# A change to a kernel

A Trainium2 kernel in Tile. Each change is traced through the code before it is run; then its result is given, and at the end why.

## The inputs

From the reference program:

~~~python
D_MODEL = 1024
BATCH = 1
SEQ = 2048
DEPTH = 1
D_MIX = D_MODEL
A_HEAD_DIM = 64
A_HEADS = (D_MIX // 2) // A_HEAD_DIM
A_WIDTH = A_HEADS * A_HEAD_DIM
DILATED_PATTERNS = ((128, 1), (512, 4), (2048, 16))
BLOCK = 128
B_HEADS = 8
QK_NOPE_DIM = 64
QK_ROPE_DIM = 32
V_HEAD_DIM = (D_MIX - A_WIDTH) // B_HEADS
B_WIDTH = B_HEADS * V_HEAD_DIM
Q_LORA_RANK = 256
KV_LORA_RANK = 128
ROPE_THETA = 10000.0
REL_BUCKETS = 32
REL_MAX_DISTANCE = 2048
EPS = 1e-6
IN_SPLITS = (A_WIDTH, A_WIDTH, A_WIDTH, A_WIDTH,
             Q_LORA_RANK, KV_LORA_RANK, QK_ROPE_DIM, B_WIDTH)
IN_COLS = sum(IN_SPLITS)
kernel_name = "hybrid_dilated_swa_mla_gated"
_drawn_inputs = setup_inputs
def setup_inputs(seed: int = 0) -> dict:
    key = jax.random.key(seed)
    ks = jax.random.split(key, 18)
    f32 = jnp.float32
    def nrm(k, shape, scale):
        return jax.random.normal(k, shape, f32) * scale
    def gain(k, shape):
        return 1.0 + 0.05 * jax.random.normal(k, shape, f32)
    x = jax.random.normal(ks[0], (BATCH, SEQ, D_MODEL), f32)
    offsets = jax.random.randint(ks[1], (BATCH, 1), 0, 1024, dtype=jnp.int32)
    positions = (jnp.arange(SEQ, dtype=jnp.int32)[None, :] + offsets).astype(jnp.int32)
    return {
        "x": x,
        "positions": positions,
        "rel_bias": nrm(ks[2], (REL_BUCKETS, A_HEADS), 0.1),
        "norm_gain": gain(ks[3], (DEPTH, D_MODEL)),
        "w_in": nrm(ks[4], (DEPTH, D_MODEL, IN_COLS), D_MODEL ** -0.5),
        "a_q_gain": gain(ks[5], (DEPTH, A_HEAD_DIM)),
        "a_k_gain": gain(ks[6], (DEPTH, A_HEAD_DIM)),
        "q_c_gain": gain(ks[7], (DEPTH, Q_LORA_RANK)),
        "w_uq": nrm(ks[8], (DEPTH, Q_LORA_RANK, B_HEADS * (QK_NOPE_DIM + QK_ROPE_DIM)), Q_LORA_RANK ** -0.5),
        "kv_c_gain": gain(ks[9], (DEPTH, KV_LORA_RANK)),
        "w_ukv": nrm(ks[10], (DEPTH, KV_LORA_RANK, B_HEADS * (QK_NOPE_DIM + V_HEAD_DIM)), KV_LORA_RANK ** -0.5),
        "qn_gain": gain(ks[11], (DEPTH, QK_NOPE_DIM)),
        "qr_gain": gain(ks[12], (DEPTH, QK_ROPE_DIM)),
        "kn_gain": gain(ks[13], (DEPTH, QK_NOPE_DIM)),
        "kr_gain": gain(ks[14], (DEPTH, QK_ROPE_DIM)),
        "w_out": nrm(ks[15], (DEPTH, D_MIX, D_MODEL), D_MIX ** -0.5),
    }
def setup_inputs(seed=0):
    import zlib
    import numpy as np
    out = dict(_drawn_inputs(seed))
    spreads = {}
    factors = {'rel_bias': 8.0,
     'norm_gain': 8.0,
     'a_q_gain': 8.0,
     'a_k_gain': 8.0,
     'q_c_gain': 8.0,
     'kv_c_gain': 8.0,
     'qn_gain': 8.0,
     'qr_gain': 8.0,
     'kn_gain': 8.0,
     'kr_gain': 8.0}
    for name, (base, spread) in spreads.items():
        noise = np.random.default_rng([zlib.crc32(name.encode()), seed]).standard_normal(out[name].shape)
        drawn = base * np.exp(spread * noise) if base else spread * noise
        out[name] = __import__('jax').numpy.asarray(drawn.astype(out[name].dtype))
    for name, factor in factors.items():
        out[name] = (out[name] * factor).astype(out[name].dtype)
    return out
~~~

## The kernel

This version passes the check below. Parts that the changes do not touch are left out, as marked.

~~~python
from contextlib import ExitStack
import numpy as np
import concourse.bass as bass
import concourse.tile as tile
from concourse import mybir
from concourse._compat import with_exitstack
import concourse._compat as _compat
def _warn_once_fixed(msg, *args, **kwargs):
    kwargs.pop("level", None)
    pass
_compat.warn_once_per_call_stack = _warn_once_fixed
_compat.log.warn_once_per_call_stack = _warn_once_fixed
try:
    import concourse.bass as _b
    _b.log.warn_once_per_call_stack = _warn_once_fixed
except Exception:
    pass
F32 = mybir.dt.float32
F32R = mybir.dt.float32r
I32 = mybir.dt.int32
AF = mybir.ActivationFunctionType
OP = mybir.AluOpType
AX = mybir.AxisListType
S = 2048
D = 1024
NB = 16
EPS = 1e-6
NEG = -1e30
TWO_PI_PARTS = (6.28125, 0.00193023681640625, 5.066394805908203e-06, 3.958120942115784e-09,
                1.0231815394945443e-11)
NP = 15
LEAD = 4
EVD = 1
PVD = 2
LAG = 18
B3 = (1,)
# ... lines 37 to 47 stand in the diff
    def __init__(self):
        self.live = []
    def add(self, stages):
        self.live.append(list(stages))
    def tick(self):
        for u in self.live:
            u.pop(0)()
        self.live = [u for u in self.live if u]
    def drain(self):
        while self.live:
            self.tick()
def weave(a, b):
    n, m = len(a), len(b)
    i = j = 0
    while i < n or j < m:
        if j >= m or (i < n and i * m <= j * n):
            a[i]()
            i += 1
        else:
            b[j]()
            j += 1
def f32(ap):
    return ap.bitcast(F32)
@with_exitstack
def hybrid_kernel(ctx: ExitStack, tc: tile.TileContext, x, positions, rel_bias, norm_gain, w_in,
                  a_q_gain, a_k_gain, q_c_gain, w_uq, kv_c_gain, w_ukv, qn_gain, qr_gain,
                  kn_gain, kr_gain, w_out, cmat, ctri, conehot, cinv, out, dbg=None):
    nc = tc.nc
    pe, dve, act, pool, sp = nc.tensor, nc.vector, nc.scalar, nc.gpsimd, nc.sync
    PSUM = bass.MemoryType.PSUM
    DRAM = bass.MemoryType.DRAM
    xv = x[0].rearrange("(b p) d -> p b d", p=128)
    yv = out[0].rearrange("(b p) d -> p b d", p=128)
    w_in = w_in[0].rearrange("(t p) n -> p t n", p=128)
    w_uq = w_uq[0].rearrange("(t p) n -> p t n", p=128)
    w_ukv = w_ukv[0]
    w_out = w_out[0].rearrange("(t p) n -> p t n", p=128)
    cp = ctx.enter_context(tc.tile_pool(name="consts", bufs=1))
    dr = ctx.enter_context(tc.tile_pool(name="dram", bufs=1, space=DRAM))
    qT = dr.tile([2, 4, 128, S], F32, name="qT")
    kT = dr.tile([2, 4, 128, S], F32, name="kT")
# ... lines 89 to 95 stand in the diff
    biasD = dr.tile([8, 128, 640], F32, name="biasD")
    CM = cp.tile([128, 272], F32, name="CM")
    sp.dma_start(CM, cmat)
    ident = CM[:, 0:128]
    D8, R8 = CM[:, 128:136], CM[:, 136:152]
    D32, R32 = CM[:, 152:184], CM[:, 184:188]
    D8b, R8b = CM[:, 188:196], CM[:, 196:212]
    D32b, R32b = CM[:, 212:244], CM[:, 244:248]
    CNT = CM[:, 248:251]
    mhalf = CM[:, 252:272]
    def rstd_pow(dst, src, n):
        pool.tensor_tensor(dst, src, mhalf[:, 0:n], op=OP.pow)
    def bcast_rows(ap, n):
        return bass.AP(tensor=ap.tensor, offset=ap.offset, ap=[[0, 128], [1, n]])
    ST = {n: ExitStack() for n in ("p1", "pz", "ps1", "psz", "pp", "pas", "pa2", "pb0", "pb2", "po1", "po2", "pss", "pso", "psx")}
    def pool_of(n, side, space=None):
        kw = dict(space=space) if space else {}
        return ST[n].enter_context(tc.tile_pool(name=n, bufs=1, side=side, reuse_waits="tile", **kw))
    PZ = pool_of("pz", "right")
    psZ = pool_of("psz", "right", PSUM)
    P1 = pool_of("p1", "left")
    psA = pool_of("ps1", "left", PSUM)
    def xtile(shape, dt=F32):
        return P1.tile(shape, dt, name="xt", tag="xt", bufs=3)
    mm_n = [0]
    def mm_tile():
        mm_n[0] += 1
        if mm_n[0] % 3:
            return psZ.tile([128, 512], F32, name="mz", bufs=2)
        return psA.tile([128, 512], F32, name="mm", bufs=1)
    def tp_tile():
        return psA.tile([128, 4, 128], F32, name="tp", bufs=3)
    deferred = []
    ends = []
    def store(dst, src):
        deferred.append((clock[0] + 1, dst, src))
    def flush(always=False):
        while deferred and (always or deferred[0][0] <= clock[0]):
            _, dst, src = deferred.pop(0)
            act.dma_start(dst, src)
    clock = [0]
    ng = cp.tile([128, 8], F32, name="ng")
    hTh, hTl = {}, {}
    XT, RST = {}, {}
    def x_load(b):
        XT[b] = xtile([128, D])
        sp.dma_start(XT[b], xv[:, b, :])
    def junk_tile():
        return P1.tile([128, 512], mybir.dt.bfloat16, name="junk", bufs=1)
    def h0(b):
        st = P1.tile([128, 4], F32, name="hst", bufs=3)
        for u in range(2):
            act.activation(junk_tile(), XT[b][:, 512 * u:512 * u + 512], AF.Square, accum_out=st[:, 2 * u:2 * u + 1])
        dve.tensor_tensor(st[:, 1:2], st[:, 0:1], st[:, 2:3], op=OP.add)
        dve.tensor_scalar(st[:, 1:2], st[:, 1:2], 1.0 / D, EPS, op0=OP.mult, op1=OP.add)
        rstd_pow(st[:, 2:3], st[:, 1:2], 1)
        RST[b] = st
    def h1(b):
        dve.tensor_scalar(XT[b], XT[b], RST[b][:, 2:3], None, op0=OP.mult)
    def h2(b):
# ... lines 156 to 159 left out
        for u in range(2):
# ... lines 161 to 166 left out
            act.activation(dh, tp, AF.Copy)
# ... lines 168 to 182 left out
    def w_load(n):
# ... lines 184 to 189 left out
        sp.dma_start(r[:, :, :n0], w_in[:, s, c0:c0 + n0])
        if n1:
            sp.dma_start(r[:, :, n0:n0 + n1], w_in[:, s, c1:c1 + n1])
    def w_split(n):
# ... lines 194 to 201 left out
        r = WRAW.pop(n)
        for j in range(2):
            k = 2 * u + j
            wh = WH[key][:, k, :w]
            act.activation(wh, r[:, j, :w], AF.Copy, scale=ng[:, k:k + 1])
            dve.scalar_tensor_tensor(WL[key][:, k, :w], r[:, j, :w], ng[:, k:k + 1], f32(wh),
                                     op0=OP.mult, op1=OP.subtract)
        w_load(n + 2)
    sp.dma_start(ng, norm_gain.rearrange("o (k p) -> p (o k)", p=128))
# ... lines 211 to 215 left out
    pos_i = P1.tile([NB, 128], I32, name="pos_i")
    sp.dma_start(pos_i, positions.rearrange("o (b p) -> (o b) p", p=128))
    invf = P1.tile([128, 16], F32, name="invf")
    sp.dma_start(invf, bcast_rows(cinv, 16))
    gains = {}
    for nm, ap, n in (("qr", qr_gain, 32), ("kr", kr_gain, 32)):
        gains[nm] = P1.tile([128, n], F32, name="g_" + nm)
        sp.dma_start(gains[nm], bcast_rows(ap, n))
    ugain = P1.tile([128, 3], F32, name="ugain")
    sp.dma_start(ugain[:, 0:2], q_c_gain.rearrange("o (k p) -> p (o k)", p=128))
    sp.dma_start(ugain[:, 2:3], kv_c_gain.rearrange("o (k p) -> p (o k)", p=128))
    gcol = P1.tile([128, 6], F32, name="gcol")
    dve.memset(gcol, 1.0)
    for i, ap in enumerate((a_q_gain, a_k_gain, qn_gain, kn_gain)):
        src = bass.AP(tensor=ap.tensor, offset=ap.offset, ap=[[1, 64], [1, 1]])
        sp.dma_start(gcol[0:64, i:i + 1], src)
        if i < 2:
            sp.dma_start(gcol[64:128, i:i + 1], src)
# ... lines 234 to 237 left out
    dve.scalar_tensor_tensor(gcol[:, 4:5], gcol[:, 0:1], 0.125, gcol[:, 1:2], op0=OP.mult, op1=OP.mult)
# ... lines 239 to 242 left out
    def rope_tables():
        a = xtile([128, 4, NB, 16])
        ti = xtile([128, NB, 16], I32)
        pf = P1.tile([128, NB], F32, name="pf")
        pt = P1.tile([NB, 128], F32, name="pt")
        dve.tensor_copy(pt, pos_i)
        tp = tp_tile()[:, 0, :NB]
        pe.transpose(tp, pt, ident[0:NB, 0:NB])
        dve.tensor_copy(pf, tp)
        ang, t1, t2, t3 = (a[:, i] for i in range(4))
        dve.tensor_tensor(ang, pf[:, :, None].to_broadcast([128, NB, 16]),
                          invf[:, None, :].to_broadcast([128, NB, 16]), op=OP.mult)
        dve.tensor_scalar(ti, ang, 0.15915494309189535, None, op0=OP.mult)
        dve.tensor_copy(t1, ti)
        for part in TWO_PI_PARTS:
            dve.scalar_tensor_tensor(ang, t1, -part, ang, op0=OP.mult, op1=OP.add)
        for cmp_op, lim, add in ((OP.is_gt, 3.1415927410125732, -6.283185307179586),
                                 (OP.is_lt, -3.1415927410125732, 6.283185307179586)):
            dve.tensor_scalar(t1, ang, lim, add, op0=cmp_op, op1=OP.mult)
            dve.tensor_add(ang, ang, t1)
        dve.tensor_scalar(ang, ang, 3.1415925, -3.1415925, op0=OP.min, op1=OP.max)
        for nm in "cs":
            tabs[nm] = P1.tile([128, NB, 16], F32, name="tab_" + nm)
# ... lines 266 to 268 left out
        dve.tensor_scalar(tabs["c"], t3, -2.0, 1.0, op0=OP.mult, op1=OP.add)
    uqh = P1.tile([128, 2, 768], F32R, name="uqh")
    uql = P1.tile([128, 2, 768], F32R, name="uql")
    ukh = P1.tile([128, 1024], F32R, name="ukh")
    ukl = P1.tile([128, 1024], F32R, name="ukl")
    def up_weights(u):
# ... lines 275 to 279 left out
        sp.dma_start(r, src)
        g = ugain[:, u:u + 1]
        act.activation(hi, r, AF.Copy, scale=g)
        dve.scalar_tensor_tensor(lo, r, g, f32(hi), op0=OP.mult, op1=OP.subtract)
    relm = P1.tile([33, 8], F32, name="relm")
    def bias_setup():
        dve.memset(relm, NEG)
        sp.dma_start(relm[0:32, :], rel_bias)
    OH = {}
    def bias_oh(i):
        OH[i] = xtile([33, 512])
        sp.dma_start(OH[i], conehot[:, i * 512:(i + 1) * 512])
    def bias_mm(i):
        p = tp_tile().rearrange("p a b -> p (a b)")
        pe.matmul(p[0:8, :], relm, OH[i], start=True, stop=True)
        st = xtile([8, 512])
        act.activation(st, p[0:8, :], AF.Copy)
        store(BV[i], st)
    def bias_rows(i):
        n = 256 if i < 2 else 128
        bv, bd = BV[:], biasD[:]
        sp.dma_start(bass.AP(tensor=bd.tensor, offset=bd.offset + 256 * i, ap=[[81920, 8], [640, 128], [1, n]]),
                     bass.AP(tensor=bv.tensor, offset=bv.offset + 4096 * i + 127, ap=[[512, 8], [-1, 128], [1, n]]))
    cT = P1.tile([128, 8, 3, 128], F32, name="cT")
    krr = P1.tile([128, 8, 32], F32, name="krr")
# ... lines 305 to 313 left out
    def v_hi(nh, src):
        v = P1.tile([128, 5, 2, 64], F32R, name="vst", bufs=2)[:, :nh]
        src = src.rearrange("p (h d) -> p h d", d=64)
        act.activation(v[:, :, 0, :], src, AF.Copy)
        return v, src
    def v_lo(v, src, b, h0_):
        dve.tensor_sub(v[:, :, 1, :], src, f32(v[:, :, 0, :]))
        store(vA[h0_:h0_ + v.shape[1]].rearrange("h (b p) d -> p b h d", p=128)[:, b],
              f32(v.rearrange("p h u d -> p h (u d)")))
    def qraw_tile():
        return P1.tile([128, 256], F32, name="qraw", bufs=5)
    def unit_g0(key, b):
        st = {}
        def s1():
            ps = PS[key, b]
            m = st["m"] = P1.tile([128, 4], F32, name="cst", bufs=3)
            raw = st["raw"] = qraw_tile()
            act.activation(raw, ps[:, :256], AF.Copy)
            st["v"] = v_hi(1, ps[:, 256:320])
            act.activation(junk_tile()[:, :256], raw, AF.Square, accum_out=m[:, 0:1])
        def s2():
            m = st["m"]
            v_lo(*st["v"], b, 0)
            dve.tensor_scalar(m[:, 1:2], m[:, 0:1], 1.0 / 256, EPS, op0=OP.mult, op1=OP.add)
            rstd_pow(m[:, 2:3], m[:, 1:2], 1)
        def s3():
            dve.tensor_scalar(st["raw"], st["raw"], st["m"][:, 2:3], None, op0=OP.mult)
        def s4():
# ... lines 342 to 344 left out
            act.activation(cT[:, b % 8, 0:2, :], tp[:, 0:2, :], AF.Copy)
        return [lambda: mm_tok(key, 320, b), s1, s2, s3, s4]
    def unit_g1(key, b):
        st = {}
        def s1():
            ps = PS[key, b]
            m = st["m"] = P1.tile([128, 8], F32, name="cst1", bufs=3)
            raw = st["raw"] = qraw_tile()
            act.activation(raw[:, :160], ps[:, :160], AF.Copy)
# ... lines 354 to 356 left out
        def s2():
            m = st["m"]
            v_lo(*st["v"], b, 1)
            dve.tensor_tensor(m[:, 2:4], m[:, 0:2], CNT[:, 1:3], op=OP.mult)
            dve.tensor_scalar(m[:, 2:4], m[:, 2:4], EPS, None, op0=OP.add)
            rstd_pow(m[:, 4:6], m[:, 2:4], 2)
        def s3():
            raw, m = st["raw"], st["m"]
            dve.tensor_scalar(raw[:, :128], raw[:, :128], m[:, 4:5], None, op0=OP.mult)
            kr = raw[:, 128:160]
            dve.scalar_tensor_tensor(kr, kr, m[:, 5:6], gains["kr"], op0=OP.mult, op1=OP.mult)
            for i, nm in enumerate("cs"):
                pool.tensor_tensor(raw[:, 160 + 32 * i:192 + 32 * i].rearrange("p (u f) -> p u f", u=2),
                                   kr.rearrange("p (u f) -> p u f", u=2),
                                   tabs[nm][:, b, None, :].to_broadcast([128, 2, 16]), op=OP.mult)
            pool.tensor_tensor(krr[:, b % 8, 0:16], raw[:, 160:176], raw[:, 208:224], op=OP.subtract)
            pool.tensor_tensor(krr[:, b % 8, 16:32], raw[:, 192:208], raw[:, 176:192], op=OP.add)
        def s4():
            tp = tp_tile()
            pe.transpose(tp[:, 0, :], st["raw"][:, 0:128], ident)
            act.activation(cT[:, b % 8, 2, :], tp[:, 0, :], AF.Copy)
        return [lambda: mm_tok(key, 288, b), s1, s2, s3, s4]
    def unit_g2(key, b):
        st = {}
# ... lines 381 to 383 left out
    def unit_qk(key, b, p0, isq):
        st = {}
        def s1():
            raw = st["raw"] = qraw_tile().rearrange("p (h d) -> p h d", d=64)
            sq = st["sq"] = P1.tile([128, 4, 64], F32, name="sq", bufs=2)
            act.activation(raw, PS[key, b][:, :256].rearrange("p (h d) -> p h d", d=64), AF.Copy)
            act.activation(sq, raw, AF.Square)
        def s2():
            m = st["m"] = P1.tile([128, 12], F32, name="qst", bufs=3)
            dve.tensor_reduce(m[:, 0:4], st["sq"], axis=AX.X, op=OP.add)
            dve.tensor_scalar(m[:, 4:8], m[:, 0:4], 1.0 / 64, EPS, op0=OP.mult, op1=OP.add)
            rstd_pow(m[:, 8:12], m[:, 4:8], 4)
        def s3():
            dve.tensor_tensor(st["raw"], st["raw"], st["m"][:, 8:12, None].to_broadcast([128, 4, 64]), op=OP.mult)
        def s4():
            tp = st["tp"] = tp_tile()
# ... lines 400 to 403 left out
            t = P1.tile([128, 2, 2, 128], F32R, name="qst_", bufs=2)
            if isq:
                act.activation(t[:, :, 0, :], tp[:, 0:2, :], AF.Copy, scale=gAcol)
                ends.append(lambda: dve.scalar_tensor_tensor(
                    t[:, :, 1, :], tp[:, 0:2, :], gAcol, f32(t[:, :, 0, :]), op0=OP.mult, op1=OP.subtract))
                for u in range(2):
                    store(qT[u, p0:p0 + 2, :, cols].rearrange("e p c -> p e c"), f32(t[:, :, u, :]))
            else:
                act.activation(t[:, :, 0, :], tp[:, 0:2, :], AF.Copy)
                ends.append(lambda: dve.tensor_sub(t[:, :, 1, :], tp[:, 0:2, :], f32(t[:, :, 0, :])))
                for u in range(2):
                    store(kT[u, p0:p0 + 2].rearrange("e (t d) c -> d (e t) c", t=2)[:, :, cols],
                          f32(t[64 * u:64 * u + 64].rearrange("p e t c -> p (e t) c")))
        return [lambda: mm_tok(key, 256, b), s1, s2, s3, s4]
    def unit_z(key, j, c, row):
        st = {}
        def s0():
            ps = st["ps"] = mm_tile() if P1 is not None else psZ.tile([128, 512], F32, name="mz", bufs=2)
            for k in range(8):
                mm3(ps, WH[key][:, k, j * 128:(j + 1) * 128], WL[key][:, k, j * 128:(j + 1) * 128],
                    hTh[c][:, k, :], hTl[c][:, k, :], k == 0, k == 7)
        def s1():
            t = PZ.tile([128, 512], F32, name="zst", bufs=2)
            act.activation(t, st["ps"], AF.Tanh, scale=0.5)
            dve.scalar_tensor_tensor(t, t, 1.0, st["ps"], op0=OP.add, op1=OP.mult)
            store(GD[row][:, c * 512:(c + 1) * 512], t)
        return [s0, s1]
    def post(b, kind):
        st = {}
        c8 = b % 8
        isq = kind == "q"
        w = 96 if isq else 128
        dst = qB if isq else kB
        def split_c():
            ks = slice(0, 2) if isq else slice(2, 3)
            ch = st["ch"] = P1.tile([128, 2, 128], F32R, name="ch", bufs=1)[:, :ks.stop - ks.start]
            cl = st["cl"] = P1.tile([128, 2, 128], F32R, name="cl", bufs=1)[:, :ks.stop - ks.start]
            act.activation(ch, cT[:, c8, ks, :], AF.Copy)
            st["ks"] = ks
        def split_l():
            dve.tensor_sub(st["cl"], cT[:, c8, st["ks"], :], f32(st["ch"]))
        def up():
            p = st["p"] = [psA.tile([128, 512], F32, name="up", bufs=2) for _ in range(2)]
            for u in range(2):
                if isq:
                    for k in range(2):
                        mm3(p[u][:, :384], st["ch"][:, k, :], st["cl"][:, k, :],
                            uqh[:, k, u * 384:(u + 1) * 384], uql[:, k, u * 384:(u + 1) * 384],
                            k == 0, k == 1)
                else:
                    mm3(p[u], st["ch"][:, 0, :], st["cl"][:, 0, :],
                        ukh[:, u * 512:(u + 1) * 512], ukl[:, u * 512:(u + 1) * 512], True, True)
        def evac():
            st["r"] = P1.tile([128, 1024], F32, name="praw", bufs=3)
            r = st["r"] = st["r"][:, :8 * w].rearrange("p (h d) -> p h d", d=w)
            for u, p in enumerate(st["p"]):
                act.activation(r[:, 4 * u:4 * u + 4, :], p[:, :4 * w].rearrange("p (h d) -> p h d", d=w), AF.Copy)
        def norm():
            r = st["r"]
            sw = 96 if isq else 64
            sq = st["sq"] = P1.tile([128, 8, 96], F32, name="psq", bufs=1)
            act.activation(sq[:, :, :sw], r[:, :, :sw], AF.Square)
        def norm2():
            sq = st["sq"]
            m = st["m"] = P1.tile([128, 48], F32, name="pst", bufs=2)
            dve.tensor_reduce(m[:, 0:8], sq[:, :, 0:64], axis=AX.X, op=OP.add)
            dve.tensor_scalar(m[:, 16:24], m[:, 0:8], 1.0 / 64, EPS, op0=OP.mult, op1=OP.add)
            rstd_pow(m[:, 32:40], m[:, 16:24], 8)
        def norm3():
            sq, m = st["sq"], st["m"]
            dve.tensor_reduce(m[:, 8:16], sq[:, :, 64:96], axis=AX.X, op=OP.add)
            dve.tensor_scalar(m[:, 24:32], m[:, 8:16], 1.0 / 32, EPS, op0=OP.mult, op1=OP.add)
# ... lines 476 to 489 stand in the diff
            dve.tensor_tensor(r[:, :, 0:64], r[:, :, 0:64], m[:, 32:40, None].to_broadcast([128, 8, 64]), op=OP.mult)
            if isq:
                dve.tensor_tensor(r[:, :, 64:96], r[:, :, 64:96],
                                  m[:, 40:48, None].to_broadcast([128, 8, 32]), op=OP.mult)
                dve.tensor_tensor(r[:, :, 64:96], r[:, :, 64:96],
                                  gains["qr"][:, None, :].to_broadcast([128, 8, 32]), op=OP.mult)
        def rope():
            r = st["r"]
            qr = P1.tile([128, 2, 8, 32], F32, name="qrp", bufs=1)
            for i, nm in enumerate("cs"):
                pool.tensor_tensor(qr[:, i].rearrange("p h (u f) -> p h u f", u=2),
                                   r[:, :, 64:96].rearrange("p h (u f) -> p h u f", u=2),
                                   tabs[nm][:, b, None, None, :].to_broadcast([128, 8, 2, 16]), op=OP.mult)
            pool.tensor_tensor(r[:, :, 64:80], qr[:, 0, :, 0:16], qr[:, 1, :, 16:32], op=OP.subtract)
            pool.tensor_tensor(r[:, :, 80:96], qr[:, 1, :, 0:16], qr[:, 0, :, 16:32], op=OP.add)
        def turn():
            for u in range(2):
                sg = P1.tile([96, 4, 128], F32, name="sg", bufs=2)
                tp = tp_tile()
                for i in range(4):
                    pe.transpose(tp[0:96, i, :], st["r"][:, 4 * u + i, 0:96], ident)
                if isq:
                    act.activation(sg, tp[0:96], AF.Copy, scale=gBcol)
                else:
                    act.activation(sg, tp[0:96], AF.Copy)
                store(dst[4 * u:4 * u + 4, :, b * 128:(b + 1) * 128].rearrange("h p c -> p h c"), sg)
        def idle():
            pass
        if isq:
            return [split_c, split_l, up, evac, norm, norm2, norm3, scale, rope, idle, turn]
        return [split_c, split_l, up, evac, norm, vout, lambda: (norm2(), vout2()), idle, scale, turn]
    def idle():
        pass
    main = Pipe()
    bg = Pipe()
    todo_bg = []
    misc = [lambda: up_weights(0), lambda: up_weights(1), lambda: up_weights(2), bias_setup, lambda: bias_oh(0)]
    for i in range(3):
        misc.append(lambda i=i: (bias_oh(i + 1) if i < 2 else None, bias_mm(i)))
    misc += [idle, idle] + [lambda i=i: bias_rows(i) for i in range(3)]
    h1(0)
    h2(0)
    credit = 0.0
    RATE = (0.32, 0.4)
    SPLIT8 = ((), (0,), (), (1,), (), (2,), (), (3,))
    SPLIT4 = ((), (0,), (1, 2), (3,))
    late = []
    for gi, (half, nm) in enumerate(seq):
        key = (half, nm)
        units = []
        if nm[0] == "z":
            zi = int(nm[1])
            for c in (2 * half, 2 * half + 1):
                for j in range(2):
                    units.append(unit_z(key, j, c, 2 * zi + j))
# ... lines 545 to 555 left out
        for i, unit in enumerate(units):
# ... lines 557 to 575 left out
            main.add(unit)
# ... lines 577 to 614 left out
            if credit >= 1 and todo_bg and todo_bg[0][2] <= clock[0]:
                credit -= 1
                kind, b, _ = todo_bg.pop(0)
                bg.add(post(b, kind))
            bg.tick()
            while ends:
                ends.pop(0)()
            if misc and not (nm == "g0" and half == 0):
                misc.pop(0)()
    main.drain()
    assert not ends
    while todo_bg:
        kind, b, _ = todo_bg.pop(0)
        bg.add(post(b, kind))
# ... lines 629 to 636 left out
    P1 = None
# ... lines 638 to 655 left out
    if dbg == "p1":
        return dict(qT=qT, kT=kT, qB=qB, kB=kB, vA=vA, vB=vB, GD=GD)
# ... lines 658 to 668 left out
    def a_load(h):
        H = HD[h]
# ... lines 671 to 673 left out
        sp.dma_start(H["bias"], biasD[h])
        H["QH"] = PAS.tile([128, S], F32R, name="QH", bufs=2)
        for u in range(2):
            sp.dma_start(f32(H["QH"][64 * u:64 * u + 64, :]), qT[0, h // 2, src, :])
        H["K"] = PAS.tile([128, S], F32R, name="K2", bufs=2)
        sp.dma_start(f32(H["K"]), kT[h % 2, h // 2])
    def a_loadl(h):
        H = HD[h]
        H["QL"] = (PA2 if h % 2 else PAS).tile([128, S], F32R, name="QL", bufs=1)
        for u in range(2):
            sp.dma_start(f32(H["QL"][64 * u:64 * u + 64, :]), qT[1, h // 2, 64 * (h % 2):64 * (h % 2) + 64, :])
    def a_loadv(h, w):
        H = HD[h]
        va = vA[h]
        V = H["V", w] = PA2.tile([128, 16, 128], F32R if w < 3 else F32, name=f"V{w}", bufs=1)
        dst = f32(V) if w < 3 else V
        def src(o, ap):
            return bass.AP(tensor=va.tensor, offset=va.offset + o, ap=ap)
        if w == 1:
            sp.dma_start(dst, src(0, [[128, 128], [16384, 16], [1, 128]]))
        elif w == 2:
            sp.dma_start(dst.rearrange("p (n r) d -> p n (r d)", r=4), src(0, [[512, 128], [65536, 4], [1, 512]]))
        else:
            sp.dma_start(dst, src(0, [[2048, 128], [1, 2048]]))
    def next_p():
# ... lines 699 to 701 left out
        return PA2.tile([128, 1024], F32, name="Pr", bufs=NP - 10)
    def next_full(i):
        if i:
            return PB2.tile([128, 1024], F32, name="Pr", bufs=4)
# ... lines 706 to 708 left out
    def s_tile(h, w, m, u):
        H = HD[h]
# ... lines 711 to 717 left out
        ps = psS.tile([128, 2, 256], F32, name="S", bufs=3)
# ... lines 719 to 727 left out
    def s_red(h, w, m, u):
        H = HD[h]
        ps = H.pop(("ps", w, m, u))
        for i in range(2):
# ... lines 732 to 736 left out
            dve.tensor_tensor_reduce(
                out=H["P", w, m][:, n, lo:256], in0=src,
                in1=H["bias"][:, (w - 1) * 256 + lo:w * 256], scale=-1.0, scalar=1e30,
                op0=OP.add, op1=OP.min, accum_out=acc)
    def s_tile3(h, m):
        H = HD[h]
        if m % 4 == 0:
            H["P", 3, m // 4 + 10] = next_p().rearrange("p (n k) -> p n k", n=8)
        ps = psS.tile([128, 2, 256], F32, name="S", bufs=3)
# ... lines 746 to 751 left out
    def s_red3(h, m):
        H = HD[h]
        ps = H.pop(("ps", m))
        for i in range(2):
            b = 2 * m + i
            dve.tensor_tensor_reduce(
                out=H["P", 3, m // 4 + 10][:, b % 8, :], in0=ps[:, i, 128 * i:128 * i + 128],
                in1=H["bias"][:, 512:640], scale=-1.0, scalar=1e30,
                op0=OP.add, op1=OP.min, accum_out=H["m"][3][:, b:b + 1])
    def expand8(src):
        e = PP.tile([128, 16, 8], F32, name="E8", bufs=1)
        EXP.tensor_tensor(e, src[:, :, None].to_broadcast([128, 16, 8]),
                          D8[:, None, :].to_broadcast([128, 16, 8]), op=OP.mult)
        return e.rearrange("p a b -> p (a b)")
    def expand32(src):
        e = PP.tile([128, 4, 4, 32], F32, name="E32", bufs=1)
        EXP.tensor_tensor(e, src[:, :, :, None].to_broadcast([128, 4, 4, 32]),
                          D32[:, None, None, :].to_broadcast([128, 4, 4, 32]), op=OP.mult)
        return e.rearrange("p r n x -> p r (n x)")
    def expand_back(src):
        e8 = PP.tile([128, 16, 8], F32, name="E8", bufs=1).rearrange("p a b -> p (a b)")
        EXP.tensor_tensor(e8.rearrange("p (x b) -> p x b", x=8), src[:, None, :].to_broadcast([128, 8, 16]),
                          D8b[:, :, None].to_broadcast([128, 8, 16]), op=OP.mult)
        e32 = PP.tile([128, 4, 4, 32], F32, name="E32", bufs=1).rearrange("p r n x -> p r (n x)")
        EXP.tensor_tensor(e32.rearrange("p r (x b) -> p r x b", x=32),
                          src.rearrange("p (b r) -> p r b", r=4)[:, :, None, :].to_broadcast([128, 4, 32, 4]),
                          D32b[:, None, :, None].to_broadcast([128, 4, 32, 4]), op=OP.mult)
        return e8, e32
    def m_fwd0(h):
        H = HD[h]
        H["e"] = expand8(H["m"][1]), expand32(H["m"][2])
    def m_fwd1(h):
        H = HD[h]
        e1, e2 = H["e"]
        c = H["c"] = psS.tile([128, 2, 256], F32, name="S", bufs=3)[:, :, 0:16]
# ... lines 787 to 791 left out
        H = HD[h]
# ... lines 793 to 797 left out
    def m_back1(h):
        H = HD[h]
        e1, e2 = H["e"]
        c = H["c"] = psS.tile([128, 2, 256], F32, name="S", bufs=3)[:, :, 0:16]
# ... lines 802 to 805 left out
        H = HD[h]
# ... lines 807 to 811 left out
    def a_exp(h, w, m, ns=range(4)):
        H = HD[h]
        if w == 3 and m // 2 in B3:
            if m % 2 == 0 and (h, m) not in exp_done:
                exp_done.add((h, m))
# ... lines 817 to 820 left out
                dve.tensor_reduce(H["den"][3][:, c], p, axis=AX.X, op=OP.add)
            return
        for n in ns:
            if (h, w, m, n) in exp_done:
                continue
            exp_done.add((h, w, m, n))
# ... lines 827 to 842 left out
    def a_trans(h, w, m, u):
        H = HD[h]
        if w < 3:
            if u == 0:
                H["pt"] = pt_n[0] % 2
                pt_n[0] += 1
                H["PT", w, m] = (PTH[H["pt"]], PTL[H["pt"]])
# ... lines 850 to 863 left out
    def a_evac(h, w, m, u):
        H = HD[h]
        tp, k = H.pop(("tp", w, m, u))
        if w < 3:
            ph, pl = (t[:, 1 + 4 * u:1 + 4 * u + k, :] for t in H["PT", w, m])
            act.activation(ph, tp[:, :k, :], AF.Copy)
            dve.tensor_sub(pl, tp[:, :k, :], f32(ph))
        else:
            t = H["PT", 3, m] = PA2.tile([128, 4, 128], F32, name="PT3", bufs=2)
            act.activation(t, tp, AF.Copy)
    def a_pv(h, w, m):
        H = HD[h]
        o = psO.tile([128, 4, 128], F32, name="O", bufs=2)
        H["O", w, m] = o
        if w == 3:
            for i in range(4):
                b = 4 * m + i
                pe.matmul(o[:, i, :], H["V", 3][:, b, :],
# ... lines 882 to 884 left out
        V = H["V", w]
# ... lines 886 to 893 left out
        for i, (j, kb, rhs, n) in enumerate(todo):
            pe.matmul(o[:, n:n + 2, :], V[:, kb, :], rhs, start=(i == 0),
                      stop=(i >= len(todo) - 2), skip_group_check=True)
    def a_acc(h, w, m):
        H = HD[h]
        if w == 1 and m == 0:
            H["acc"] = PA2.tile([128, S], F32, name="acc", bufs=2)
        acc, o = H["acc"], H["O", w, m]
        o = o.rearrange("p a b -> p (a b)")
        if w == 1:
            act.activation(acc[:, 512 * m:512 * m + 512], o, AF.Copy)
        elif w == 2:
            a = view(acc, 2)[:, m, :]
            dve.tensor_tensor(a, o, a, op=OP.add)
        else:
            a = view(acc, 3)[:, 4 * m:4 * m + 4, :]
            dve.tensor_tensor(a, o.rearrange("p (r a) -> p r a", r=4), a, op=OP.add)
    def a_den0(h):
        H = HD[h]
        e8 = PP.tile([128, 16, 8], F32, name="E8", bufs=1).rearrange("p a b -> p (a b)")
        EXP.tensor_tensor(e8.rearrange("p (x b) -> p x b", x=8), H["den"][3][:, None, :].to_broadcast([128, 8, 16]),
                          D8b[:, :, None].to_broadcast([128, 8, 16]), op=OP.mult)
        e32 = PP.tile([128, 4, 4, 32], F32, name="E32", bufs=1).rearrange("p r n x -> p r (n x)")
        EXP.tensor_tensor(e32.rearrange("p n (x r) -> p n x r", x=32),
                          H["den"][2].rearrange("p r n -> p n r")[:, :, None, :].to_broadcast([128, 4, 32, 4]),
                          D32b[:, None, :, None].to_broadcast([128, 4, 32, 4]), op=OP.mult)
        H["e"] = e8, e32
    def a_den1(h):
        H = HD[h]
        e8, e32 = H["e"]
        c = H["c"] = psS.tile([128, 2, 256], F32, name="S", bufs=3)[:, 0, 0:16]
        pe.matmul(c, e8, R8b, start=True, stop=False, skip_group_check=True)
        for n in range(4):
            pe.matmul(c[:, 4 * n:4 * n + 4], e32[:, n, :], R32b, start=False, stop=False, skip_group_check=True)
        pe.matmul(c, ident, H["den"][1], start=False, stop=True, skip_group_check=True)
    def a_den2(h):
        H = HD[h]
        H["rden"] = PA2.tile([128, 16], F32, name="rden", bufs=2)
        dve.reciprocal(H["rden"], H["c"])
    def a_shift(h):
        H = HD[h]
        H["bot"] = PA2.tile([64, S], F32, name="bot", bufs=1)
        sp.dma_start(H["bot"], H["acc"][64:128, :])
        H["g"] = PA2.tile([64, S], F32, name="gA_", bufs=1)
        sp.dma_start(H["g"], GD[h // 2][64 * (h % 2):64 * (h % 2) + 64, :])
    def a_out(h, m):
        H = HD[h]
        s = slice(512 * m, 512 * m + 512)
        tp = psS.tile([128, 4, 128], F32, name="T", bufs=3)
# ... lines 943 to 945 left out
    def a_out2(h, m):
        H = HD[h]
        s = slice(512 * m, 512 * m + 512)
        tp = H["tp", "out"]
        g = H["g"][:, s]
        dve.tensor_tensor(g, tp[0:64].rearrange("p a b -> p (a b)"), g, op=OP.mult)
        o = H["bot"][:, s]
        (dve if h == 7 else pool).tensor_tensor(o, H["acc"][0:64, s], o, op=OP.add)
        pool.tensor_tensor(o, o, g, op=OP.mult)
    def a_store(h):
        sp.dma_start(mixD[h], HD[h]["bot"])
# ... lines 957 to 1037 left out
    PB0 = PB2 = PO1 = PO2 = None
    WO, MX = {}, {}
    def o_raw(k):
        return (PO1 if k < 4 else PO2).tile([128, D], F32, name="oraw", bufs=1 if k < 4 else 2)
    def o_w(k):
        p = PO1 if k < 4 else PO2
        hi = p.tile([128, D], F32R, name=f"woh{k}")
        lo = p.tile([128, D], F32R, name=f"wol{k}")
        r = o_raw(k)
        sp.dma_start(r, w_out[:, k, :])
        act.activation(hi, r, AF.Copy)
        pool.tensor_sub(lo, r, f32(hi))
        WO[k] = hi, lo
    def o_mix(c, k):
        if c == 0 and k < 3:
            hi = PO1.tile([128, 512], F32R, name=f"mh{k}")
            lo = PO1.tile([128, 512], F32R, name=f"ml{k}")
        else:
            hi = PO2.tile([128, 512], F32R, name="mh", bufs=12)
            lo = PO2.tile([128, 512], F32R, name="ml", bufs=12)
        r = PO1.tile([128, 512], F32, name="mraw1") if c == 0 and k < 3 else PO2.tile([128, 512], F32, name="mraw", bufs=2)
        for e in range(2):
            sp.dma_start(r[64 * e:64 * e + 64, :], mixD[2 * k + e][:, 512 * c:512 * c + 512])
        dve.tensor_scalar(hi, r, 0.5, None, op0=OP.mult)
        dve.scalar_tensor_tensor(lo, r, 0.5, f32(hi), op0=OP.mult, op1=OP.subtract)
        MX[c, k] = hi, lo
    def o_mm(b, k):
        c, o = divmod(b, 4)
        if k == 0:
            XO[b] = PO2.tile([128, D], F32, name="xo", bufs=4)
            sp.dma_start(XO[b], xv[:, b, :])
            PSO[b] = [psX.tile([128, 512], F32, name="po", bufs=8) for _ in range(2)]
        lh, ll = (t[:, o * 128:(o + 1) * 128] for t in MX[c, k])
        for u in range(2):
            s = slice(512 * u, 512 * u + 512)
            mm3(PSO[b][u], lh, ll, WO[k][0][:, s], WO[k][1][:, s], k == 0, k == 7)
    def o_end(b):
        for u in range(2):
            s = slice(512 * u, 512 * u + 512)
            dve.tensor_tensor(XO[b][:, s], PSO[b][u], XO[b][:, s], op=OP.add)
            sp.dma_start(yv[:, b, s], XO[b][:, s])
    XO, PSO = {}, {}
    def b_raw(h, which, u):
        H = HB[h]
        r = PB0.tile([96, 512], F32, name="qkraw", bufs=4)
        sp.dma_start(r, (kB if which == "k" else qB)[h, :, 512 * u:512 * u + 512])
        H["raw", which, u] = r
    def b_split(h, which, u):
        H = HB[h]
        if u == 0:
            p = PB2 if h % 2 else PB0
            H[which, "h"] = p.tile([96, S], F32R, name=which + "Bh", bufs=1)
            H[which, "l"] = p.tile([96, S], F32R, name=which + "Bl", bufs=1)
        rv = H.pop(("raw", which, u))
        hi, lo = (H[which, t][:, 512 * u:512 * u + 512] for t in "hl")
        pool.tensor_scalar(hi, rv, 1.0, None, op0=OP.mult)
        pool.tensor_sub(lo, rv, f32(hi))
# ... lines 1095 to 1102 stand in the diff
        sp.dma_start(H["g"], GD[4 + h // 2][64 * (h % 2):64 * (h % 2) + 64, :])
    def p_part(h, c, d, col, n):
        return HB[h]["P", c, d][col // 1024][:, col % 1024:col % 1024 + n]
    def b_s(h, c, d, pc):
        H = HB[h]
        i = 4 * c + d
        if pc == 0:
            H["P", c, d] = []
            H["ms", c, d] = PP.tile([128, 8], F32, name="msB", bufs=7)
        if pc % 2 == 0:
            if pc < c:
                p = next_full(pc // 2)
            elif (h, c) == (0, 0):
                if d % 2 == 0:
                    H["P0"] = next_full(0)
                p = H["P0"][:, 512 * (d % 2):512 * (d % 2) + 512]
            else:
                p = PB2.tile([128, 512], F32, name="Ph", bufs=8)
            H["P", c, d].append(p)
        diag = pc == c
        n = 128 * (d + 1) if diag else 512
        nm = max(n, 256)
        ps = psS.tile([128, 512], F32, name="S", bufs=3)
        q = slice(128 * i, 128 * i + 128)
        k = slice(512 * pc, 512 * pc + nm)
        pe.matmul(ps[:, :nm], H["q", "h"][:, q], H["k", "h"][:, k], start=True, stop=False)
        pe.matmul(ps[:, :nm], H["q", "h"][:, q], H["k", "l"][:, k], start=False, stop=False)
        pe.matmul(ps[:, :nm], H["q", "l"][:, q], H["k", "h"][:, k], start=False, stop=True)
        in1 = TRI[:, 512 - n:512] if diag else zero.to_broadcast([128, 512])
        ms = H["ms", c, d]
        dve.tensor_tensor_reduce(out=p_part(h, c, d, 512 * pc, n), in0=ps[:, :n], in1=in1,
                                 scale=-SCALE_B, scalar=ms[:, pc - 1:pc] if pc else 1e30, op0=OP.add, op1=OP.min,
                                 accum_out=ms[:, pc:pc + 1])
    def b_exp(h, c, d):
        H = HB[h]
        ms = H["ms", c, d]
        n = 512 * c + 128 * (d + 1)
        b = ms[:, c:c + 1]
        if d == 0:
            H["den", c] = PP.tile([128, 2, 4], F32, name="denB", bufs=3)
        for i, t in enumerate(H["P", c, d]):
            t = t[:, :min(n - 1024 * i, 1024)]
            act.activation(t, t, AF.Exp, bias=b, scale=-1.0, accum_out=H["den", c][:, i, d:d + 1])
    def b_t(h, c, j):
        H = HB[h]
        d0 = max(0, j - 4 * c)
# ... lines 1149 to 1171 stand in the diff
        den = H["den", c]
        if c > 1:
            dve.tensor_tensor(rd, den[:, 0, :], den[:, 1, :], op=OP.add)
            dve.reciprocal(rd, rd)
        else:
            dve.reciprocal(rd, den[:, 0, :])
        tp = psS.tile([128, 4, 128], F32, name="T", bufs=3)
        for d in range(4):
            pe.transpose(tp[:, d, :], rd[:, d:d + 1].to_broadcast([128, 128]), ident)
# ... lines 1181 to 1199 stand in the diff
    def b_pre(h):
        ws = [(w, u) for w in "kq" for u in range(4)]
        out = []
        for i, (w, u) in enumerate(ws):
            def f(i=i, w=w, u=u):
                for j in (range(3) if i == 0 else (i + 2,)):
                    if j < 8:
                        b_raw(h, *ws[j])
                b_split(h, w, u)
            out.append(f)
        return out
    def b_blocks_s(h, c):
        out = []
        for d in range(4):
            for pc in range(c + 1):
                def f(d=d, pc=pc):
                    b_s(h, c, d, pc)
                    if pc == c:
                        b_exp(h, c, d)
                out.append(f)
        return out
    def b_blocks_p(h, c):
        nj = 4 * c + 4
        out = []
        for j in range(nj):
            def f(j=j):
                b_t(h, c, j)
                if j >= 2 and j % 2 == 0:
                    b_pv(h, c, j - 2)
                if j == nj - 1:
                    b_pv(h, c, nj - 2)
                    b_out(h, c)
            out.append(f)
        return out
    def b_side_s(h):
        side = {}
        if h < 7:
            for i, f in enumerate(b_pre(h + 1)):
                side.setdefault((12 if h else SIDE0) + 2 * i, []).append(f)
            side.setdefault(29 if h else 37, []).append(lambda: b_loadv(h + 1))
            side.setdefault(31 if h else 38, []).append(lambda: b_loadg(h + 1))
        return side
    for h in range(8):
        nxt = []
        if h + 2 < 8:
            nxt, after = lead(h + 2, LEAD)
        if h == 7:
            ps = seq_p(h)
            weave(ps[:CUT7], rest)
            ST["pas"].close()
            PB0 = pool_of("pb0", "left")
            TRI = PB0.tile([128, 512], F32, name="TRI")
            sp.dma_start(TRI, ctri)
            weave(ps[CUT7:], b_pre(0) + [lambda: b_loadv(0)] + b_blocks_s(0, 0))
            break
        weave(seq_p(h), rest + nxt)
        rest = after if h + 2 < 8 else []
    weave(tail(7), b_blocks_s(0, 1))
    ST["pa2"].close()
    if dbg == "pA":
# ... lines 1260 to 1267 stand in the diff
    b_loadg(0)
    s_all = [f for h in range(8) for c in range(4) for f in b_blocks_s(h, c)]
    p_all = [(h, c, j, f) for h in range(8) for c in range(4) for j, f in enumerate(b_blocks_p(h, c))]
    side = {}
    for h in range(7):
        for k, fs in b_side_s(h).items():
            side[40 * h + k] = fs
    late = [f for k in range(4) for f in (lambda k=k: o_w(k), lambda k=k: o_mix(0, k))][:7]
    ns = 12
    for i, (h, c, j, f) in enumerate(p_all):
        while ns < min(i + LAG, len(s_all)):
            for g in side.get(ns, ()):
                g()
            s_all[ns]()
            ns += 1
        f()
        if h and (c, j) == (0, 3):
            act.dma_start(mixD[7 + h], HB[h - 1]["g"])
        if (h, c, j) == (6, 3, 15):
            ST["pb0"].close()
            PO1 = pool_of("po1", "left")
        if h == 7 and late and j % 2:
            late.pop(0)()
    ST["pb2"].close()
    ST["pso"].close()
    ST["pss"].close()
    if dbg == "pB":
        return dict(mixA=mixD[:8], mixB=mixD[8:])
    PO2 = pool_of("po2", "right")
    psX = pool_of("psx", "left", PSUM)
    o_mix(0, 3)
    for k in range(4, 8):
        o_w(k)
        o_mix(0, k)
    for k in range(4):
        for b in range(4):
            o_mm(b, k)
    for b in range(4):
        for k in range(4, 8):
            o_mm(b, k)
        o_end(b)
        o_mix(1, 2 * b)
        o_mix(1, 2 * b + 1)
    for b in range(4, 16):
        c, o = divmod(b, 4)
        for k in range(8):
            o_mm(b, k)
            if c < 3 and k in (2, 5):
                o_mix(c + 1, 2 * o + (k == 5))
        o_end(b)
    for n in ("psx", "po2", "po1", "pp"):
        ST[n].close()
def _constants():
    p = np.arange(128)
# ... lines 1322 to 1367 left out
~~~

## The check

Each version is built for the chip and then run in the instruction-level simulator with its race detector on. The run must end, and the outputs must be finite and agree with the reference within bounds. A version can fail by a data race, a semaphore race, a deadlock, NaN or inf, wrong values, a read of memory that it has not written, or a refusal by the build. The simulator fills memory that was never written with NaN and refuses most reads of bytes that still belong to an earlier tile. Tile gives a tile its slot at its first write; tiles of one tag take their slots in the order in which the code first writes them, while other ready work may be reordered; a deadlock over slots is found when the kernel is built.

## Change 1, to the kernel above

~~~diff
--- before.py
+++ after.py
@@ -37,11 +37,10 @@
 LDS = 6
 EXA = 2
 ZC = 8
-OBP = False
-GRP = False
 SIDE0 = 22
 CUT7 = 15
-NPT = 4
+NPT = 6
+EVB = (0, 1)
 SCALE_B = 96.0 ** -0.5
 QA0, KA0, VA0, ZA0, CQ0, CKV0, KR0, ZB0 = 0, 512, 1024, 1536, 2048, 2304, 2432, 2464
 class Pipe:
@@ -89,7 +88,7 @@
     qB = dr.tile([8, 96, S], F32, name="qB")
     kB = dr.tile([8, 96, S], F32, name="kB")
     vA = dr.tile([8, S, 128], F32, name="vA")
-    vB = dr.tile([8, S, 128], F32, name="vB")
+    vB = dr.tile([8, S, 64], F32, name="vB")
     GD = [dr.tile([128, S], F32, name=f"GD{i}") for i in range(8)]
     mixD = [dr.tile([64, S], F32, name=f"mixD{i}") for i in range(16)]
     BV = dr.tile([3, 8, 512], F32, name="BV")
@@ -476,14 +475,11 @@
             rstd_pow(m[:, 40:48], m[:, 24:32], 8)
         def vout():
             r = st["r"]
-            vs = P1.tile([128, 8, 2, 64], F32R, name="vs", bufs=1)
-            st["vs"] = vs
-            act.activation(vs[:, :, 0, :], r[:, :, 64:128], AF.Copy)
+            vs = st["vs"] = P1.tile([128, 8, 64], F32, name="vs", bufs=1)
+            act.activation(vs, r[:, :, 64:128], AF.Copy)
         def vout2():
             r, vs = st["r"], st["vs"]
-            dve.tensor_sub(vs[:, :, 1, :], r[:, :, 64:128], f32(vs[:, :, 0, :]))
-            store(vB[:].rearrange("h (b p) d -> p b h d", p=128)[:, b],
-                         f32(vs.rearrange("p h u d -> p h (u d)")))
+            store(vB[:].rearrange("h (b p) d -> p b h d", p=128)[:, b], vs)
             pool.tensor_copy(r[:, :, 64:96], krr[:, c8, None, :].to_broadcast([128, 8, 32]))
         def scale():
             r, m = st["r"], st["m"]
@@ -1095,8 +1091,8 @@
     def b_loadv(h):
         H = HB[h]
         va = vB[h]
-        H["V"] = (PB2 if h % 2 else PB0).tile([128, 16, 128], F32R, name="VB", bufs=1)
-        sp.dma_start(f32(H["V"]), va.rearrange("(j p) d -> p j d", p=128))
+        H["V"] = (PB2 if h % 2 else PB0).tile([128, 16, 64], F32, name="VB", bufs=1)
+        sp.dma_start(H["V"], va.rearrange("(j p) d -> p j d", p=128))
     def b_loadg(h):
         H = HB[h]
         H["g"] = PB2.tile([64, S], F32, name="gB_", bufs=2)
@@ -1149,23 +1145,24 @@
         tp = psS.tile([128, 4, 128], F32, name="T", bufs=3)
         for d in range(d0, 4):
             pe.transpose(tp[:, d, :], p_part(h, c, d, 128 * j, 128), ident)
-        ph = PB2.tile([128, 4, 128], F32R, name="phB", bufs=NPT)
-        pl = PB2.tile([128, 4, 128], F32R, name="plB", bufs=NPT)
-        act.activation(ph[:, d0:, :], tp[:, d0:, :], AF.Copy)
-        dve.tensor_sub(pl[:, d0:, :], tp[:, d0:, :], f32(ph[:, d0:, :]))
-        H["pt", c, j] = (ph, pl, d0)
+        pt = PB2.tile([128, 4, 128], F32, name="ptB", bufs=NPT)
+        if EVB[(h * 5 + c * 3 + j) % len(EVB)]:
+            dve.tensor_copy(pt[:, d0:, :], tp[:, d0:, :])
+        else:
+            act.activation(pt[:, d0:, :], tp[:, d0:, :], AF.Copy)
+        if (c, j) == (0, 1):
+            pool.memset(pt[:, 0, :], 0.0)
+            d0 = 0
+        H["pt", c, j] = pt, d0
     def b_pv(h, c, j):
         H = HB[h]
         if j == 0:
             H["O", c] = psO.tile([128, 4, 128], F32, name="O", bufs=2)
         V, o = H["V"], H["O", c]
-        pts = [(j + e, *H.pop(("pt", c, j + e))) for e in range(2)]
-        for k, ph, pl, d0 in pts:
-            pe.matmul(o[:, d0:, :], V[:, k, :], ph[:, d0:, :], start=(k == 0), stop=False,
-                      skip_group_check=True)
-        for k, ph, pl, d0 in pts:
-            pe.matmul(o[:, d0:, :], V[:, k, :], pl[:, d0:, :], start=False, stop=(k == 4 * c + 3),
-                      skip_group_check=True)
+        for e in range(2):
+            pt, d0 = H.pop(("pt", c, j + e))
+            pe.matmul(o[64 * e:64 * e + 64, d0:, :], V[:, j + e, :], pt[:, d0:, :], start=(j == 0),
+                      stop=(j == 4 * c + 2), skip_group_check=True)
     def b_out(h, c):
         H = HB[h]
         rd = PB2.tile([128, 4], F32, name="rdB", bufs=2)
@@ -1181,19 +1178,9 @@
         o = H["O", c]
         ob = PB2.tile([64, 4, 128], F32, name="obB", bufs=1)
         act.activation(ob, o[64:128], AF.Copy)
-        if OBP:
-            ot = PB2.tile([64, 4, 128], F32, name="otB", bufs=1)
-            act.activation(ot, o[0:64], AF.Copy)
-            pool.tensor_tensor(ob, ot, ob, op=OP.add)
-        else:
-            dve.tensor_tensor(ob, o[0:64], ob, op=OP.add)
+        dve.tensor_tensor(ob, o[0:64], ob, op=OP.add)
         gv = H["g"][:, 512 * c:512 * c + 512].rearrange("p (d q) -> p d q", d=4)
-        if GRP:
-            gr = PB2.tile([64, 4, 128], F32, name="grB", bufs=1)
-            act.activation(gr, tp[0:64], AF.Copy)
-            pool.tensor_tensor(gv, gr, gv, op=OP.mult)
-        else:
-            dve.tensor_tensor(gv, tp[0:64], gv, op=OP.mult)
+        dve.tensor_tensor(gv, tp[0:64], gv, op=OP.mult)
         pool.tensor_tensor(gv, ob, gv, op=OP.mult)
         if (h, c) == (7, 3):
             sp.dma_start(mixD[15], H["g"])
@@ -1260,8 +1247,7 @@
         return dict(mixA=mixD[:8])
     PB2 = pool_of("pb2", "right")
     for n, shape, k, dt in (("rdB", [128, 4], 2, F32), ("obB", [64, 4, 128], 1, F32),
-                            ("Ph", [128, 512], 8, F32), ("phB", [128, 4, 128], NPT, F32R),
-                            ("plB", [128, 4, 128], NPT, F32R), ("Pr", [128, 1024], 4, F32)):
+                            ("Ph", [128, 512], 8, F32), ("ptB", [128, 4, 128], NPT, F32), ("Pr", [128, 1024], 4, F32)):
         PB2.tile(shape, dt, name=n, bufs=k)
     TRI = PB2.tile([128, 512], F32, name="TRI2")
     sp.dma_start(TRI, ctri)
~~~

### Trace

1. The hunks, in order.
 - Constants: `OBP` and `GRP` go, `NPT` becomes 6, `EVB = (0, 1)` is new.
 - `vB` in DRAM goes from [8, S, 128] to [8, S, 64].
 - `vout`/`vout2`: tag `vs` in P1 becomes [128, 8, 64] F32; the `dve.tensor_sub` for the low half goes.
 - `b_loadv`: tag `VB` becomes [128, 16, 64] F32.
 - `b_t`: `phB` and `plB` become one tag `ptB`, F32, evacuated by VectorE or ScalarE, with a GpSimd memset at (c, j) = (0, 1).
 - `b_pv`: two fp32 matmuls per pair of key blocks, into partitions 0-63 and 64-127 of `o`.
 - `b_out`: the `OBP` and `GRP` branches go.
 - The pre-declaration list of PB2 names `ptB`.

2. Constants. The printed uses of `OBP` and `GRP` are the two branches of `b_out`, both removed. `EVB` is defined at module level before `b_t` runs. The tuple is indexed by `(h * 5 + c * 3 + j) % len(EVB)`, which is 0 or 1. `phB` and `plB` appear in no other printed line. No name is left dangling on the page.

3. Does the value path through DRAM keep its shape? `vs` is [128, 8, 64], from `r[:, :, 64:128]` with w = 128 for the k kind, so the widths match. The destination `vB[:].rearrange("h (b p) d -> p b h d", p=128)[:, b]` is [128, 8, 64]. Over b = 0..15 and 128 rows, all 2048 rows of all 8 heads are written. The load takes `vB[h]` = [2048, 64] as "(j p) d -> p j d" = [128, 16, 64], equal to `VB`. Row 128j+p lands at V[p, j, :], which is the key index that `pt` has on its partitions for block j. Both DMAs are F32 to F32, so no cast on a queue that cannot do one.

4. Is `r` overwritten before `vs` has it? `pool.tensor_copy(r[:, :, 64:96], krr...)` overwrites columns that `act.activation(vs, r[:, :, 64:128], AF.Copy)` reads. Before, the VectorE subtraction also read them. Now the only earlier reader is the ScalarE copy, one stage earlier. It is a tracked write after read on one tile, so Tile puts a wait from ScalarE to GpSimd. The store reads `vs` only; the slot (`bufs=1`) is released after that DMA, and the stage at which the store is deferred has not moved. Closed.

5. Space. P1's `vs` shrinks from 4096 to 2048 bytes per partition. `VB` shrinks from 8192 to 4096. In PB2, `phB`+`plB` took 2*4*2048 = 16384 bytes and `ptB` takes 6*2048 = 12288. Each pool shrinks.

6. Slots of `ptB`. For c = 0: b_t(0), b_t(1), b_t(2), b_pv(0), b_t(3), b_pv(2). At most three tiles are unread when the first `b_pv` is written, and two remain at the end of a group. For c = 3, nj = 16: at j = 8 tiles 6, 7, 8 are live and `b_pv(6)` pops 6 and 7; at j = 15 tiles 14 and 15 go to `b_pv(14)`. Six slots exceed three, so no first write of `ptB` waits on a matmul written later.

7. Queue order with alternate evacuation. Tag `T` has 3 slots, and each `tp` is now read by one engine. `b_t` for j needs only its transposes, which need P after `b_exp`. Could a VectorE copy placed in front of a reduction of `b_s` close a cycle? That copy needs a P tile whose reduction and exponential are written earlier, and the later reduction needs a P slot, freed by transposes written earlier, and matmuls that need an `S` slot and the q and k splits. These arrows point backward in program order, so they form no cycle.

8. Is every byte of `pt` written before `b_pv` reads it? `d0 = max(0, j - 4 * c)`. For c = 0: j = 0 gives 0, j = 1 gives 1, j = 2 gives 2, j = 3 gives 3. The copy writes `pt[:, d0:, :]`, and `b_pv` reads `pt[:, d0:, :]`. For j = 1 the memset fills `pt[:, 0, :]` and then `d0 = 0`, so the read covers columns 0-127 from the memset and 128-511 from the copy. The transposes and the copy used d0 = 1 before it was changed, so no unwritten `tp[:, 0, :]` is read. For c = 1, j = 0..4 give 0 and j = 7 gives 3; no other case changes.

9. Memset ordering. It runs on GpSimd, while its neighbour copy is on VectorE for even h (5h+1 odd) and ScalarE for odd h. The two regions are disjoint, so neither orders the other. Could the memset hit a slot still read by an earlier matmul? For h = 1 the slot had an occupant. The memset is an access to the new tile, and Tile makes accesses to a reused slot wait for the old tile's release; the matmul that reads the whole tile then depends on both writers. SBUF is the target, so the rule that GpSimd cannot touch PSUM does not apply. Closed on the basis that Tile creates all semaphores.

10. The matmul operands. `V[:, j + e, :]` is [128, 64] F32, stationary with K = 128 and 64 columns; `pt[:, d0:, :]` is [128, up to 512] F32 moving. The dtypes agree, as F32R is gone from both. `bias_mm` already issues an F32 matmul of 512 columns. The output is at partition 0 or 64 with 64 partitions, in one 2 KiB bank. The Trainium skill's TensorE page ties the column tile to the output's start partition, at 0/32/64/96, so 64 is legal. K spans all rows, so there is no row-tile difference, and the PSUM page allows different column tiles in one bank.

11. Accumulation flags. The pair at j = 0 has `start` true for e = 0 and for e = 1. Does the second clear the first's bits? The PSUM page of the Trainium skill gives the zero region as the bank times the quadrants written: e = 0 clears quadrants 0 and 1, e = 1 clears 2 and 3. They are disjoint. Does each start cover every column used later? For c > 0, both have d0 = 0. For c = 0, e = 1 would have had d0 = 1 and left o[64:128, 0, :] unwritten, but the memset makes it 0: the start covers 512 columns and writes zeros there. Later trips: j = 2 with d0 = 2 on the lower half and d0 = 3 on the upper, both inside covered columns. `stop` is at j = 4c+2: 2 for c = 0, 14 for c = 3, the last even j. Each half has its stop.

12. The meaning of `b_out`. Formerly the halves of `o` were products with V's high and low parts; now they are even and odd key blocks. `act.activation(ob, o[64:128], AF.Copy)` and `dve.tensor_tensor(ob, o[0:64], ob, op=OP.add)` add them, so the sum runs over all blocks. For c = 0, d = 0 only block 0 contributes, and the upper half gives 0. Masked positions of the diagonal block come from the exponential of the TRI-masked scores, as before. The tensor input from PSUM is one per instruction in both VectorE lines, and the only SBUF one starts at partition 0.

13. Precision. The high/low split of values and probabilities is replaced by F32 operands, with no F32R rounding on the page. Error does not grow from the removal of the low terms.

14. Weighing. Shapes, slots, flags and fill all close. The riskiest new access is the read of `pt[:, 0:, :]` at (0, 1) with the start into partitions 64-127; `pool.memset(pt[:, 0, :], 0.0)` with `d0 = 0` closes it. What remains is the builder's handling of an fp32 matmul at column tile 64, for which no printed rule speaks against it. The forecast is that the version passes.

Verdict before the run: it passes the check (chance of passing: 86 in 100).

### Result

The version passed the check.

## Why change 1 passed

A near version read memory that it had not written, or went out of bounds:

~~~text
RuntimeError: Attempt to read data for psum tensor O_12994 (id: 932) accessed memory that's potentially conflicting with
  - O_12779 (line 872, id: 904)
~~~

From that version to this one:

~~~diff
--- before.py
+++ after.py
@@ -1151,4 +1151,7 @@
         else:
             act.activation(pt[:, d0:, :], tp[:, d0:, :], AF.Copy)
+        if (c, j) == (0, 1):
+            pool.memset(pt[:, 0, :], 0.0)
+            d0 = 0
         H["pt", c, j] = pt, d0
     def b_pv(h, c, j):
~~~

The delicate place is `o[64:128, 0, :]` for c = 0. `b_pv` now sends even key blocks to partitions 0-63 and odd ones to 64-127. For c = 0, `d0 = max(0, j - 4 * c)` gives 1 at j = 1, so the first matmul into the upper half would cover columns 128-511 only, and j = 3 covers 384-511. `b_out` nevertheless reads the half whole: `act.activation(ob, o[64:128], AF.Copy)`.

The passing version prevents this with `pool.memset(pt[:, 0, :], 0.0)` and `d0 = 0`: the matmul with `start=(j == 0)` covers all 512 columns and writes zeros in the first 128, the right sum, since query block 0 sees only key block 0. The near version differs by exactly these lines, and its read of O_12994 met bytes of the earlier tile O_12779. The message names no reading instruction; the ScalarE copy in `b_out` is the likely one. The deciding rule, no read of an earlier tile's bytes, comes from the stated check and the message.

Before the change, one matmul at k = 0, with d0 = 0 and a 128-column V, wrote all of `o`. The two starts do not disturb each other: the PSUM page clears bits per bank and written quadrants, here 0-1 and 2-3.

The trace in hindsight. Steps 8 and 11 decided it: step 11 names the hole `o[64:128, 0, :]` and step 8 shows the memset and `d0 = 0` filling its operand; the near version's run confirms that cause. One step has false words. Step 6: "two remain at the end of a group"; the last trip calls `b_pv(nj - 2)`, which pops both, so zero remain. The peak of three live tiles against six slots stands.

Step 14 left the fp32 matmul at column tile 64 to the builder; the result settles that it builds and simulates within bounds. Step 13's precision claim is borne out to the check's bounds. A chip run of either version: not run.

To carry over. When one accumulator tile is split into partition halves fed by different blocks, check for each half that its matmuls together cover every column a later whole-tile read takes, above all in the diagonal group where the starting column is trimmed.
